# A change to a kernel

A Trainium2 kernel in raw Bass. Each change is traced through the code before it is run; then its result is given, and at the end why.

## The inputs

From the reference program:

~~~python
D_MODEL = 1024
BATCH = 1
SEQ = 256
DEPTH = 2
HEAD_DIM = 64
RET_HEADS = 4
RET_DK = 64
RET_DV = 128
DIL_HEADS = 4
SB_HEADS = 4
MIX_WIDTH = RET_HEADS * RET_DV + DIL_HEADS * HEAD_DIM + SB_HEADS * HEAD_DIM
IN_SIZES = (RET_HEADS * RET_DK, RET_HEADS * RET_DK, RET_HEADS * RET_DV, RET_HEADS * RET_DV,
            DIL_HEADS * HEAD_DIM, DIL_HEADS * HEAD_DIM, DIL_HEADS * HEAD_DIM,
            SB_HEADS * HEAD_DIM, SB_HEADS * HEAD_DIM, SB_HEADS * HEAD_DIM)
IN_WIDTH = sum(IN_SIZES)
D_FF = 2816
BLOCK = 128
RET_CHUNK = 128
WINDOWS = (128, 512, 2048)
DILATIONS = (1, 4, 16)
ROPE_THETA = 10000.0
ALPHA = (2.0 * DEPTH) ** 0.25
BETA = (8.0 * DEPTH) ** -0.25
LN_EPS = 1e-5
GN_EPS = 1e-6
FFN_RES = 0.5
N_MOD = 9
GRID_W = 64
CTX_LEN = 256
N_Q_HEADS = 8
N_KV_HEADS = 2
ATTN_WIDTH = N_Q_HEADS * HEAD_DIM
KV_WIDTH = N_KV_HEADS * HEAD_DIM
Q_BLOCK = 128
POOL_WINDOWS = (2, 4, 8, 16)
N_POOL_GROUPS = 4
POOL_GROUP_DIM = 128
CONV_WIDTH = D_MODEL
CONV_K = 3
def setup_inputs(seed=0):
    out = dict(first_inputs(seed))
    for name, value in second_inputs(seed + 1).items():
        if name != "x":
            out[name + "_2"] = value
    return out
def setup_inputs(seed=0):
    import zlib
    import numpy as np
    out = dict(_drawn_inputs(seed))
    spreads = {}
    factors = {'b_ada': 5.326,
     'ctx_2': 8.0,
     'c_ctx_2': 5.193,
     'b_mod_2': 8.0,
     'q_norm_g_2': 8.0,
     'k_norm_g_2': 8.0,
     'pool_scale_2': 8.0}
    for name, (base, spread) in spreads.items():
        noise = np.random.default_rng([zlib.crc32(name.encode()), seed]).standard_normal(out[name].shape)
        drawn = base * np.exp(spread * noise) if base else spread * noise
        out[name] = __import__('jax').numpy.asarray(drawn.astype(out[name].dtype))
    for name, factor in factors.items():
        out[name] = (out[name] * factor).astype(out[name].dtype)
    return out
~~~

## The kernel

This version passes the check below. Parts that the changes do not touch are left out, as marked.

~~~python
from contextlib import ExitStack
import numpy as np
import concourse.bass as bass
from concourse import mybir
F32 = mybir.dt.float32
R32 = mybir.dt.float32r
ALU = mybir.AluOpType
ACT = mybir.ActivationFunctionType
AX_X = mybir.AxisListType.X
P = 128
S = 256
TT = S // P
D = 1024
KC = D // P
FF = 2816
TILES = FF // P
STEP = 2 * P
PAIRS = (TILES - 2) // 4
LAYERS = 2
# ... lines 20 to 33 left out
MOD2 = 9 * LAYERS
# ... lines 35 to 41 stand in the diff
MIX_S = tuple(6 + u % 6 for u in range(MIX_IN_USES)) + (0, 1, 2, 6)
# ... lines 43 to 45 left out
HALVED = (1, 4, 6, 8)
# ... lines 47 to 54 stand in the diff
FEW_BANKS = (0, 1, 2, 3, 5, 6, 7, 0)
UT_TURNS = [0, 1, 3, 4, 5, 7, 9, 10, 11, 12]
# ... lines 57 to 62 stand in the diff
    def at(self, name, inst=0):
# ... lines 64 to 68 left out
def stack_constants():
# ... lines 70 to 101 left out
    row, col = np.repeat(np.arange(S // 64), 64).astype(f32), np.tile(np.arange(64), S // 64).astype(f32)
# ... lines 103 to 106 left out
    for g, w in enumerate((2, 4, 8, 16)):
        for q in range(S):
            lo, hi = max(q - w // 2, 0), min(q + w // 2, S)
# ... lines 110 to 117 left out
def build(nc, A, out):
    with ExitStack() as ctx:
        def sb(name, shape):
            return ctx.enter_context(nc.sbuf_tensor(name, shape, F32))
        def sem(name):
            return ctx.enter_context(nc.semaphore(name))
        def steps(name, names):
            return Steps(sem(name), names)
        ds = bass.ds
# ... lines 127 to 129 left out
        with nc.sbuf_tensor("below_parts", [P, 8, 2048], F32):
            with nc.sbuf_tensor("parts", [P, 19968], R32) as parts:
# ... lines 132 to 134 left out
        W = sb("W", [P, SLOTS, 2048])
# ... lines 136 to 138 left out
        qm = sb("qm", [P, 12, S])
# ... lines 140 to 145 stand in the diff
        gain_row = sb("gain_row", [P, D])
        mod_acc = sb("mod_acc", [P, D])
        mod_bias = sb("mod_bias", [P, 256])
        mod_out = sb("mod_out", [P, 256])
        first_row = [mod_out, mod_acc[:, 0:256]]
# ... lines 151 to 157 stand in the diff
        scale_c = sb("scale_c", [P, KC])
# ... lines 159 to 180 left out
        psum = ctx.enter_context(nc.psum_tensor("psum", [P, 8, 512], F32))
        def part(of, at, *shape):
            n = int(np.prod(shape))
            v = of[:, at:at + n]
            names = "abcd"[:len(shape)]
            if len(shape) > 1:
                v = v.rearrange(f"p ({' '.join(names)}) -> p {' '.join(names)}", **dict(zip(names[:-1], shape)))
            return v
# ... lines 189 to 191 left out
        silu_g = part(att_0, 0, 2, S)
        h_now = part(att_0, 512, 2, S)
# ... lines 194 to 199 left out
        h_hi = part(parts, 16384, 2, S)
        h_lo = part(parts, 16896, 2, S)
# ... lines 202 to 263 left out
        landed = [sem(f"landed{s}") for s in range(SLOTS)]
        spare_landed = [sem(f"spare_landed{s}") for s in range(SPARE)]
        first_landed = [sem(f"first_mod_landed{c}") for c in range(8)]
        mod_landed = [sem(f"mod_landed{s}") for s in range(2)]
        mod_freed = [sem(f"mod_freed{s}") for s in range(2)]
        bias_landed = sem("mod_bias_landed")
        odd_bias = sem("odd_mixer_bias_landed")
        zeroed = sem("zeroed")
        cond_sig = sem("cond_sigmoid")
        pe_mod = sem("mod_acc_summed")
        cond_made = sem("conditions")
        cond_set = sem("cond_now_set")
        mod_taken = sem("mod_taken")
        mod_stored = sem("mod_stored")
        hi_gu = sem("gate_up_high")
        hi_d = sem("down_high")
        lo_gu = sem("gate_up_low")
        lo_d = sem("down_low")
        u_low = sem("uT_low")
# ... lines 283 to 288 stand in the diff
        rows_landed = sem("gate_landed")
# ... lines 290 to 304 left out
        tr_act = sem("uT_half_act")
        tr_dve = sem("uT_half_dve")
# ... lines 307 to 337 left out
        e_dve = steps("expert_dve", ["h", "gT", "R"])
# ... lines 339 to 345 stand in the diff
                                     ("cin", range(SLOTS), 1), ("cout", range(4), 1),
# ... lines 347 to 358 left out
        def _(sp):
            def mod_bias_row(job, first=False):
                if not first:
                    sp.wait_ge(mod_taken, job)
                sp.dma_start(mod_bias[0:97:32, :], A["mod_b"][ds(job, 1), :].rearrange("a (h n) -> (a h) n", h=4)
                             ).then_inc(bias_landed, 16)
            def mix_bias_row(job, n):
                sp.wait_ge(mod_taken, job - 1 if n else job)
                sp.dma_start(mix_bias[n % 2][0:97:32, :], A["mod_b"][job:job + 1, :].rearrange("a (h n) -> (a h) n", h=4)
                             ).then_inc(odd_bias if n % 2 else bias_landed, 16)
            def chunk_of(job, c):
                return A["mod_w"][ds(job, 1), 256 * c:256 * c + 256, :].rearrange("a (k p) n -> p (a k) n", p=P)
            def mod_chunk(job, c, row=None):
                sp.wait_ge(mod_freed[c % 2], 2 * job + c // 2)
                if c == 3:
                    if row is None:
                        mod_bias_row(job)
                    else:
                        mix_bias_row(job, row)
                sp.dma_start(part(W_mod[:, c % 2, :], 0, 2, D), chunk_of(job, c)).then_inc(mod_landed[c % 2], 16)
            def first_chunk(b):
                sp.dma_start(part(first_mod[b], 0, 2, D), chunk_of(b // 4, b % 4)).then_inc(first_landed[b], 16)
            def last_first_chunks():
                first_chunk(6)
                sp.wait_ge(mod_freed[0], 1)
# ... lines 384 to 390 left out
            sp.dma_start(x_tok[:, :, :], A["x"].rearrange("(t p) d -> p t d", p=P)).then_inc(s_x, 16)
            def step_weights(l, k, parity, j, used, between=lambda: None):
                names = ("ffn1_w_gate", "ffn1_w_up", "ffn1_w_down") if k == 0 else ("ffn2_w_gate", "ffn2_w_up", "ffn2_w_down")
                b = 3 * ((parity + k) % 2)
                sp.wait_ge(lo_gu, used)
                for n in range(2):
                    src = A[names[n]][ds(l, 1), :, ds(j * STEP, STEP)]
                    sp.dma_start(part(W[:, b + n, :], 0, KC, STEP), src.rearrange("a (k p) n -> p (a k) n", p=P)
                                 ).then_inc(landed[b + n], 16)
                between()
                sp.wait_ge(lo_d, used)
                src = A[names[2]][ds(l, 1), ds(j * STEP, STEP), :]
                sp.dma_start(part(W[:, b + 2, :], 0, 2, D), src.rearrange("a (k p) n -> p (a k) n", p=P)
                             ).then_inc(landed[b + 2], 16)
            def ffn_stream(l, k):
                base = 1 + l * (2 * TILES) + k * TILES
                step_weights(l, k, 0, 0, max(base - 2, 1), last_first_chunks if (l, k) == (0, 0) else (lambda: None))
# ... lines 408 to 433 stand in the diff
                        last = u - 6 if u < MIX_IN_USES else s
                        sp.wait_ge(m_pe.s, m_pe.at(f"p{MIX_GROUPS[last // 2]}1", l))
                    if u < MIX_IN_USES:
                        g, half = MIX_GROUPS[u // 2], u % 2
                        src = A["w_in"][ds(l, 1), 512 * half:512 * half + 512, 512 * g:512 * g + 512]
                        dst = part(W[:, s, :], 0, 4, 512)
                    else:
                        r0 = 256 * (u - MIX_IN_USES)
                        src = A["w_out"][ds(l, 1), r0:r0 + 256, :]
                        dst = part(W[:, s, :], 0, 2, D)
# ... lines 444 to 449 stand in the diff
                    sp.wait_ge(lo_gu, 1 + FFN_TILES)
                    sp.wait_ge(lo_d, 1 + FFN_TILES)
                sp.dma_start(part(W[:, s, :], 0, KC, 256),
                             A["w_mix_in"][:, 256 * g:256 * g + 256].rearrange("(k p) n -> p k n", p=P)
                             ).then_inc(landed[s], 16)
            def rows_of(w, s, g):
                sp.dma_start(part(W[:, s, :], 0, 2, D), w[256 * g:256 * g + 256, :].rearrange("(k p) n -> p k n", p=P)
                             ).then_inc(landed[s], 16)
            for g in range(4):
                if g == 3:
                    sp.wait_ge(pe_down, 1 + FFN_TILES)
                rows_of(A["w_mix_out"], MIXOUT_S[g], g)
            gate_and_up = (A["w_exp_gate"], A["w_exp_up"])
            def pair_half(layer, e, n, pair, s):
                sp.dma_start(part(W[:, s, :], 0, 2, D), gate_and_up[n][layer, ds(e, 1), 2 * P * pair:2 * P * pair + 2 * P, :]
                             .rearrange("a (p j) n -> p (a j) n", j=2)).then_inc(landed[s], 16)
# ... lines 466 to 549 left out
        def _(pool):
# ... lines 551 to 613 left out
            for layer in range(LAYERS):
                row = MOD2 + 6 * layer + 5
# ... lines 616 to 633 left out
            for s in range(6, 10):
                row = MOD2 + 3 * (s - 6)
# ... lines 636 to 646 left out
        def _(pe):
# ... lines 648 to 652 left out
            def mod_quarter(job, done, c, bank=6, first=None):
                if c == 0:
                    if first is None:
                        pe.wait_ge(mod_taken, job)
                    pe.wait_ge(cond_set, done + 1)
                if first is None:
                    pe.wait_ge(mod_landed[c % 2], job * 32 + 16 * (c // 2 + 1 - 2 * FIRST_JOBS))
                else:
                    pe.wait_ge(first_landed[4 * job + c], 16)
                w = W_mod[:, c % 2, :] if first is None else first_mod[4 * job + c]
                for kk in range(2):
                    for q in range(4):
                        ins = pe.matmul(psum[32 * q:32 * q + 32, bank, 0:256], cond_now[:, 2 * c + kk, :],
                                        part(w, 0, 2, D)[:, kk, 256 * q:256 * q + 256],
                                        start=(c == 0 and kk == 0), stop=(c == 3 and kk == 1), skip_group_check=True)
                ins.then_inc(mod_freed[c % 2], 1)
            def mod_sum(job, bank=6, acc=mod_acc):
                pe.wait_ge(mod_freed[1], job * 2 + 2)
                pe.wait_ge(mod_taken, job)
                for q in range(4):
                    ins = pe.matmul(psum[32 * q:32 * q + 32, bank, 0:256], K["ones"][:, 0:32], acc[:, 256 * q:256 * q + 256],
                                    start=True, stop=True, skip_group_check=True)
                ins.then_inc(pe_mod, 1)
            def turn(src, ready):
# ... lines 677 to 707 left out
            def ffn(l, k):
                f0 = 1 + l * (2 * TILES) + k * TILES
# ... lines 710 to 723 left out
                def down_rows(t, tt, ns=range(3)):
                    for n in ns:
                        h_, w = passes[n]
# ... lines 727 to 731 left out
                def down_ready(t, i=0):
                    pe.wait_ge(lo_d, f0 + i * 4 + (t + 1))
                    pe.wait_ge(dve_h, f0 + i * 4 + (t + 1))
                def down(t, i=0):
                    down_ready(t, i)
                    down_rows(t, 0)
                    down_rows(t, 1).then_inc(pe_down, 1)
# ... lines 739 to 741 left out
                def four(i, last):
# ... lines 743 to 749 stand in the diff
                    four(i, False)
# ... lines 751 to 762 stand in the diff
                    for h in halves:
                        ins = pe.matmul(psum[:, 2 * t + h, :], src(kc)[:, P * t:P * t + P], w[:, kc % 2, 512 * h:512 * h + 512],
                                        start=(kc == order[0]), stop=(kc == order[-1]), skip_group_check=True)
                return ins
            def mixer(l):
                if l == 0:
# ... lines 769 to 775 stand in the diff
                    for kc in range(KC):
                        u = 2 * MIX_GROUPS.index(g) + kc // 4
                        s = slot(u) if kc % 4 == 0 else MIX_S[u]
                        ins = pe.matmul(psum[:, bank, :], uT[:, kc, P * t:P * t + P],
# ... lines 780 to 786 stand in the diff
                        for t in range(TT):
                            ins = pe.transpose(psum[:, bank, S * n + P * t:S * n + P * t + P],
                                               proj[:, t, col + P * hb:col + P * hb + P], ident[:, :])
                    ins.then_inc(m_pe.sig(f"qk{g}"), 1)
                def scores(b):
# ... lines 792 to 801 left out
                    ins.then_inc(m_pe.sig(f"A{b}"), 1)
# ... lines 803 to 855 left out
                heads_turned(4, 6)
# ... lines 857 to 863 stand in the diff
                scores(1)
# ... lines 865 to 868 left out
                scores(2)
# ... lines 870 to 876 stand in the diff
                pe.wait_ge(m_act.s, m_act.at("ev10", l))
# ... lines 878 to 880 left out
                pe.wait_ge(m_dve.s, m_dve.at("rot0", l))
# ... lines 882 to 888 stand in the diff
                scores(4)
# ... lines 890 to 903 left out
                def y_now(kc):
                    return y_back[:, kc - 4, :] if kc >= 4 else uT[:, kc, :]
                y_turned(4)
                y_turned(6)
                values(4)
# ... lines 909 to 915 stand in the diff
                pe.wait_ge(m_dve.s, m_dve.at("y", l))
                y_turned(0)
                y_turned(2)
# ... lines 919 to 925 stand in the diff
# ... lines 926 to 933 left out
            for job in range(FIRST_JOBS):
                pe.wait_ge(mod_taken, job + 1)
# ... lines 936 to 1216 left out
        def _(act):
            copy = ACT.Identity
            def mod_row(job, row=mod_out):
                act.wait_ge(mod_taken, job + 1)
                act.dma_start(mod_rows[ds(job, 1), :].rearrange("a (h n) -> (a h) n", h=4), row[0:97:32, :]
                              ).then_inc(mod_stored, 16)
            def turn_tiles(inst, s, split=False):
                act.wait_ge(tr_pe, inst * 4 + 3)
                for kc in range(KC // 2):
                    src = psum[:, 6, P * kc:P * kc + P]
# ... lines 1227 to 1233 left out
            def turn_first(inst, s):
                act.wait_ge(cols_ready, s + 1)
                for kc in range(KC // 2 if inst in SHARED_TURNS else KC):
                    if kc % 4 == 0:
                        act.wait_ge(tr_pe, inst * 4 + kc // 4 + 1)
                    src = psum[:, 4 + kc // 4, P * (kc % 4):P * (kc % 4) + P]
# ... lines 1240 to 1267 left out
            def high_gate_up(l, k, t, i=0):
                f0 = 1 + l * (2 * TILES) + k * TILES
# ... lines 1270 to 1273 left out
                act.wait_ge(pe_gu, f0 + i * 4 + (t - 1) if t else max(f0 - 1, 1))
# ... lines 1275 to 1277 left out
                ins.then_inc(hi_gu, 1)
            def ffn(l, k, then=None):
                f0 = 1 + l * (2 * TILES) + k * TILES
                def high_down(t, i=0):
                    b, n = weights(l, k, t, i)
                    if t % 2 == 0:
                        act.wait_ge(landed[b + 2], n)
                    act.wait_ge(pe_down, f0 + i * 4 + (t - 1) if t else f0)
                    act.activation(d_hi[:, t % 2, :], part(W[:, b + 2, :], 0, 2, D)[:, t % 2, :], copy
                                   ).then_inc(hi_d, 1)
                def silu(t, i=0):
                    act.wait_ge(pe_gu, f0 + i * 4 + (t + 1))
# ... lines 1290 to 1308 stand in the diff
            def mixer(l):
                if l == 0:
                    act.wait_ge(s_mixer_const, 16 * len(MIXER_ONLY))
                def evacuate(g, t, bank):
# ... lines 1313 to 1319 stand in the diff
                    act.wait_ge(m_pe.s, m_pe.at(f"qk{g}", l))
                    for hh in range(2):
                        rows_ = slice(64 * hh, 64 * hh + 64)
                        act.activation(qm[rows_, NH * kind + 2 * hb + hh, :], bk[rows_, 0:S], copy)
                    act.activation(kT[:, 2 * kind + hb, :], bk[:, S:2 * S], copy).then_inc(m_act.sig(f"qk{g}"), 1)
# ... lines 1325 to 1349 left out
                row_out(0)
                evacuate(5, 1, 5)
                row_out(1)
# ... lines 1353 to 1359 stand in the diff
                evacuate(1, 0, 0)
# ... lines 1361 to 1365 left out
                act.wait_ge(m_pe.s, m_pe.at("C2", l))
# ... lines 1367 to 1373 stand in the diff
                    ins = act.activation(y_back[:, 2 * b:2 * b + 2, :], part(psum[:, 6 + b, :], 0, 2, S), copy)
                ins.then_inc(tr_act, 1)
                act.drain()
                act.activation(proj[:, :, RG:RG + 512], proj[:, :, RG:RG + 512], ACT.Silu).then_inc(m_act.sig("silu_g"), 1)
# ... lines 1378 to 1386 left out
            for l in range(LAYERS):
# ... lines 1388 to 1395 left out
                mixer(l)
# ... lines 1397 to 1403 stand in the diff
            act.drain()
# ... lines 1405 to 1412 left out
            ins.then_inc(tr_act, 1)
# ... lines 1414 to 1416 left out
            for t in range(TT):
                act.wait_ge(m2_pe.s, m2_pe.at(f"c{t}"))
                act.activation(ctx_kv[:, t, :], psum[:, t, 0:256], copy).then_inc(m2_act.sig(f"c{t}"), 1)
# ... lines 1420 to 1504 left out
            for fb in range(KC):
# ... lines 1506 to 1513 left out
                act.activation(conv_b[:, fb % 2, :], bk[:, 0:S], copy).then_inc(cv_act.sig(f"f{fb}"), 1)
# ... lines 1515 to 1517 left out
                root(9, t)
        @block.vector
        def _(dve):
            mul, add, sub = ALU.mult, ALU.add, ALU.subtract
            def mod_blocks(job, done, b0, b1, acc=mod_acc):
                for b in range(b0, b1):
                    c, kk = b // 2, b % 2
                    if b:
                        dve.drain()
                    if kk == 0 or b == b0:
                        dve.wait_ge(mod_landed[c % 2], job * 32 + 16 * (c // 2 + 1 - 2 * FIRST_JOBS))
                    w = part(W_mod[:, c % 2, :], 0, 2, D)[:, kk, :]
                    col = cond[:, ds(job, 1), b:b + 1].rearrange("p a k -> p (a k)")
                    if b == 0:
                        dve.wait_ge(pe_mod, done + 1)
                        ins = dve.tensor_scalar(acc[:, :], w, col, None, mul)
                    else:
                        ins = dve.scalar_tensor_tensor(acc[:, :], w, col, acc[:, :], mul, add)
                    if kk:
                        ins.then_inc(mod_freed[c % 2], 1)
            def mod_row(job, ready, bank=6, row=None, bias=mod_bias, odd=0):
                dve.wait_ge(*ready)
                if bias is mod_bias:
                    dve.wait_ge(bias_landed, job * 16 + (16 - 16 * odd))
                else:
                    dve.wait_ge(odd_bias, 16 * odd)
                if row is None:
                    dve.wait_ge(mod_stored, job * 16)
                    row = mod_out
                dve.tensor_tensor(row[:, :], psum[:, bank, 0:256], bias[:, :], add).then_inc(mod_taken, 1)
# ... lines 1548 to 1560 left out
            def turn_tiles(inst, split=False):
# ... lines 1562 to 1569 left out
                for kc in range(KC // 2, KC):
                    src = psum[:, 7, P * (kc % 4):P * (kc % 4) + P]
# ... lines 1572 to 1676 left out
            def low_gate_up(l, k, t, i=0):
                f0 = 1 + l * (2 * TILES) + k * TILES
                b = 3 * ((t // 2 + k) % 2)
                dve.wait_ge(hi_gu, f0 + i * 4 + (t + 1))
                dve.wait_ge(pe_gu, f0 + i * 4 + (t - 1) if t else max(f0 - 1, 1))
# ... lines 1682 to 1685 left out
                ins.then_inc(lo_gu, 1)
            def ffn(l, k, then=None):
                f0 = 1 + l * (2 * TILES) + k * TILES
                s = 3 * l + 2 * k
                def low_down(t, i=0):
                    b = 3 * ((t // 2 + k) % 2)
                    dve.wait_ge(hi_d, f0 + i * 4 + (t + 1))
                    dve.wait_ge(pe_down, f0 + i * 4 + (t - 1) if t else f0)
                    dve.tensor_tensor(d_lo[:, t % 2, :], part(W[:, b + 2, :], 0, 2, D)[:, t % 2, :],
# ... lines 1695 to 1729 stand in the diff
                for t in range(TT):
# ... lines 1731 to 1740 left out
                    dve.tensor_tensor(x4[:, :, 0, :], a4[:, :, 0, :], b4[:, :, 0, :], sub)
# ... lines 1742 to 1754 stand in the diff
                    dve.wait_ge(m_act.s, m_act.at(f"ev{group}1", l))
                    rotate(l, kind, table)
                def heads(g, bank):
                    kind, hb = g // 2, g % 2
                    bk = psum[:, bank, :]
# ... lines 1760 to 1768 left out
                def maxima(b):
                    dve.wait_ge(m_pe.s, m_pe.at(f"A{b}", l))
# ... lines 1771 to 1811 left out
                def sticks(b):
                    dve.wait_ge(m_pe.s, m_pe.at(f"B{b}", l))
                    dve.tensor_tensor(att[b % 2], att[b % 2], pair(b), add).then_inc(m_dve.sig(f"s{b}"), 1)
# ... lines 1815 to 1822 left out
                def decayed(b):
                    dve.wait_ge(m_pe.s, m_pe.at(f"A{b}", l))
# ... lines 1825 to 1828 left out
                mixer_blocks(0)
# ... lines 1830 to 1849 stand in the diff
                stick_mask(1)
# ... lines 1851 to 1867 stand in the diff
                    for h in range(NH):
# ... lines 1869 to 1873 left out
                dve.tensor_scalar(rstd[:, :], mv[:, :, 1], GN_EPS, None, add).then_inc(m_dve.sig("gn_var"), 1)
# ... lines 1875 to 1877 left out
                for t in range(TT):
                    for h in range(NH):
                        n = NH * t + h
                        dve.tensor_scalar(y_tok[:, t, RDV * h:RDV * h + RDV], psum[:, 4 + t, RDV * h:RDV * h + RDV],
                                          mv[:, n, 0:1], rstd[:, n:n + 1], sub, mul)
                dve.drain()
                dve.wait_ge(m_act.s, m_act.at("silu_g", l))
                dve.tensor_tensor(y_tok[:, :, 0:512], y_tok[:, :, 0:512], proj[:, :, RG:RG + 512], mul).then_inc(m_dve.sig("y"), 1)
                for b in range(2):
# ... lines 1887 to 1894 stand in the diff
            dve.drain()
            for n, (a, b) in enumerate(((0, MOD2), (MOD2, CTX_ROW), (CTX_ROW, JOBS))):
                dve.tensor_copy(cond[:, a:b, :], cvec[:, 0, n, :].unsqueeze(1).to_broadcast([P, b - a, KC]))
# ... lines 1898 to 1906 left out
            for l in range(LAYERS):
                s = 3 * l
                turn_tiles(4 * l, split=True)
                if l == 0:
                    low_gate_up(0, 0, 1)
                    dve.wait_ge(mod_stored, 16 * FIRST_JOBS)
                ffn(l, 0)
                columns(s + 1, (tr_act, 4 * l + 2))
                norm(s, ((acc_t0, s + 1), (pe_down, l * (2 * TILES) + (1 + TILES))), ALPHA, 0.5, LN_EPS)
                turn_tiles(4 * l + 1)
                times_gain(s + 1)
# ... lines 1918 to 1924 stand in the diff
                ffn(l, 1, (1, 0) if l == 0 else None)
                if l == LAYERS - 1:
                    dve.engine_nop().then_inc(tr_dve, 1)
                columns(s + 3, (tr_act, 4 * l + 5))
# ... lines 1929 to 1993 left out
            def experts(layer):
                X = slice(0, EXPERTS)
# ... lines 1996 to 2005 left out
                src, dst = psum[X, 5, 0:S], route[X, 1, :]
                for r in range(CAP // 8):
# ... lines 2008 to 2011 left out
                    src, dst = dst, route[X, 1 + (r + 1) % 2, :]
# ... lines 2013 to 2114 left out
def kernel(**inputs):
# ... lines 2116 to 2132 left out
    mod_b = g["b_mod_2"].reshape(12, D)
# ... lines 2134 to 2150 left out
~~~

## The check

Each version is built for the chip and then run in the instruction-level simulator with its race detector on. The run must end, and the outputs must be finite and agree with the reference within bounds. A version can fail by a data race, a semaphore race, a deadlock, NaN or inf, wrong values, a read of memory that it has not written, or a refusal by the build. The simulator fills memory that was never written with NaN and refuses most reads of bytes that still belong to an earlier tile.

## Change 1, to the kernel above

~~~diff
--- before.py
+++ after.py
@@ -35,7 +35,9 @@
 CTX_ROW = MOD2 + 6 * LAYERS
 JOBS = CTX_ROW + 2
 FIRST_JOBS = 2
-JOBS_LAYER = 3 * PAIRS
+FFN_ROWS = PAIRS + 1
+MIX_ROWS = 3
+JOBS_LAYER = 2 * FFN_ROWS + MIX_ROWS
 assert FIRST_JOBS + LAYERS * JOBS_LAYER == JOBS
 MIX_IN_USES = IN_W * D // (P * 2048)
 MIX_USES = MIX_IN_USES + D * D // (P * 2048)
@@ -47,8 +49,9 @@
 ROUTER_TURNS = (10, 12)
 SHARED_TURNS = (0, 1, 4, 5, 11)
 PAIRED_COLUMNS = (7, 9)
-MIX_BANK = (3, 3, 3, 1, 6)
-MIX_CHUNKS = {2: (0, 2), 6: (2, 6), 8: (6, 10), 9: (10, 12), 10: (12, 14), 11: (14, 16), 12: (16, 18)}
+MIX_BANK = (3, 3, 1)
+MIX_CHUNKS = {2: (0, 2), 6: (2, 6), 8: (6, 8), 9: (8, 10), 10: (10, 12)}
+EXTRA_SLOT = 6
 SLOTS = 12
 SPARE = 8
 FEW = 2 * CAP
@@ -57,6 +60,12 @@
 ATT = [(DIL, 0), (STB, 0), (DIL, 1), (STB, 1), (RET, 0), (RET, 1)]
 def paired_rows(b):
     return slice(2 * P * (b // 2) + b % 2, 2 * P * (b // 2 + 1), 2)
+def ffn_job(l, k):
+    return l * JOBS_LAYER + FIRST_JOBS + k * (FFN_ROWS + MIX_ROWS)
+def mix_job(l):
+    return l * JOBS_LAYER + FIRST_JOBS + FFN_ROWS
+def odd_before(l, k):
+    return 3 * l + 2 * k
 class Steps:
     def __init__(self, sem, names):
         self.s, self.names, self.next = sem, list(names), 0
@@ -140,6 +149,7 @@
         x_tok = sb("x_tok", [P, TT, D])
         uT = sb("uT", [P, KC, S])
         y_tok = tmp
+        extra_acc = uT[:, 0:4, :].rearrange("p a b -> p (a b)")
         first_mod = [W_mod[:, 0, :], W_mod[:, 1, :]] + [W[:, s, :] for s in (6, 7, 3, 4, 5)] + [W_mod[:, 0, :]]
         gate_att = sb("gate_att", [P, 2, D])
         gate_row, att_0 = gate_att[:, 0, :], gate_att[:, 1, :]
@@ -151,7 +161,7 @@
         cond = sb("cond", [P, JOBS, KC])
         cond_now = sb("cond_now", [P, KC, 32])
         mix_bias = [mod_bias, cond_now[:, :, :].rearrange("p k n -> p (k n)")]
-        mix_acc = [mod_acc, att_0, mod_acc, mod_acc, mod_acc]
+        mix_acc = [mod_acc, att_0, mod_acc]
         cvec = sb("cvec_sb", [P, 2, 3, KC])
         ctx_mod = cvec[:, 0, 0:2, :]
         shift_c = sb("shift_c", [P, KC])
@@ -283,6 +293,9 @@
         pe_gu = sem("pe_gate_up")
         act_silu = sem("act_silu")
         dve_h = sem("dve_hidden")
+        h_made = sem("hidden_multiplied")
+        h_high = sem("hidden_high")
+        extra_freed = sem("extra_mod_chunk_summed")
         pe_down = sem("pe_down")
         cols_landed = sem("shift_scale_landed")
         cols_ready = sem("scale_plus_one")
@@ -339,7 +352,7 @@
         FFN_TILES = 2 * LAYERS * TILES
         MIXIN_S, MIXOUT_S = (7, 0, 6, 1, 2), (3, 4, 5, 8)
         STEPS = 2 * PAIRS + 1
-        LAYER_FILLS = [STEPS + 1] * 3 + [STEPS] * 3 + [3] + [2] * 5
+        LAYER_FILLS = [STEPS + 1] * 3 + [STEPS] * 3 + [3 + 8] + [2] * 5
         fills = [LAYERS * n for n in LAYER_FILLS]
         before = {}
         for phase, slots_, units in (("in", MIXIN_S, 1), ("out", MIXOUT_S, 1), ("moe0", range(SLOTS), EXPERTS),
@@ -408,26 +421,38 @@
                 if l == 0 and k == 0:
                     sp.wait_ge(mod_freed[1], 4)
                 if k == 1:
-                    for c in (2, 3):
-                        mod_chunk(l * JOBS_LAYER + (FIRST_JOBS + 2 * PAIRS - 1), c, PAIRS - 1)
                     sp.wait_ge(m_pe.s, m_pe.at("out", l))
-                with sp.Fori(0, PAIRS) as i:
+                def two_steps(i, last=False):
                     for r in range(2):
                         def chunk(c):
-                            mod_chunk(l * JOBS_LAYER + i + (FIRST_JOBS + 2 * PAIRS * k), c)
+                            mod_chunk(i + ffn_job(l, k), c)
                         step_weights(l, k, r + 1, i * 2 + (r + 1), base + i * 4 + 2 * r, lambda: chunk(2 * r))
                         chunk(2 * r + 1)
+                        if r == 0 and not last:
+                            sp.wait_ge(extra_freed, i + (4 * (2 * l + k) + 1))
+                            job = ffn_job(l, k) + PAIRS
+                            src = A["mod_w"][job:job + 1, ds(i * 256, 256), :]
+                            sp.dma_start(part(W[:, EXTRA_SLOT, :], 0, 2, D), src.rearrange("a (k p) n -> p (a k) n", p=P)
+                                         ).then_inc(landed[EXTRA_SLOT], 16)
+                with sp.Fori(0, PAIRS - 1) as i:
+                    two_steps(i)
+                sp.wait_ge(mod_taken, ffn_job(l, k))
+                job = ffn_job(l, k) + PAIRS
+                sp.dma_start(mix_bias[1][0:97:32, :], A["mod_b"][job:job + 1, :].rearrange("a (h n) -> (a h) n", h=4)
+                             ).then_inc(odd_bias, 16)
+                two_steps(PAIRS - 1, last=True)
             for l in range(LAYERS):
                 ffn_stream(l, 0)
                 def mix_chunks(first, end):
                     for n in range(first, end):
-                        mod_chunk(l * JOBS_LAYER + (FIRST_JOBS + PAIRS + n // 4), n % 4, n // 4)
+                        mod_chunk(mix_job(l) + n // 4, n % 4, n // 4)
                 for u in range(MIX_USES):
                     s = MIX_S[u]
                     if u in MIX_CHUNKS:
                         mix_chunks(*MIX_CHUNKS[u])
                     if u < 2:
                         sp.wait_ge(pn_x, l * 6 + 2)
+                        sp.wait_ge(extra_freed, 8 * l + 5)
                     elif u < 6:
                         sp.wait_ge(pe_down, l * (2 * TILES) + (1 + TILES))
                     elif s >= 6:
@@ -444,6 +469,7 @@
                     sp.dma_start(dst, src.rearrange("a (k p) n -> p (a k) n", p=P)).then_inc(landed[s], 16)
                 ffn_stream(l, 1)
             sp.wait_ge(m_pe.s, m_pe.at("out", LAYERS - 1))
+            sp.wait_ge(extra_freed, 8 * LAYERS + 1)
             for g in (2, 0, 1, 3, 4):
                 s = MIXIN_S[g]
                 if g == 1:
@@ -743,7 +769,7 @@
                     for t in range(1, 5):
                         gate_up(t + 1, i)
                         if t == 3:
-                            mod_sum(l * JOBS_LAYER + i + (FIRST_JOBS + 2 * PAIRS * k))
+                            mod_sum(i + ffn_job(l, k))
                         if t < 4 or not last:
                             down(t, i)
                 with pe.Fori(0, PAIRS - 1) as i:
@@ -751,12 +777,13 @@
                 four(PAIRS - 1, True)
                 down_ready(TILES - 2)
                 down_rows(TILES - 2, 0)
+                mod_sum(ffn_job(l, k) + PAIRS, acc=extra_acc)
                 down_rows(TILES - 2, 1, (0, 2))
                 down_ready(TILES - 1)
                 down_rows(TILES - 1, 0).then_inc(acc_t0, 1)
                 down_rows(TILES - 2, 1, (1,)).then_inc(pe_down, 1)
                 down_rows(TILES - 1, 1).then_inc(pe_down, 1)
-                pe.wait_ge(mod_taken, l * JOBS_LAYER + (FIRST_JOBS + PAIRS + 2 * PAIRS * k))
+                pe.wait_ge(mod_taken, ffn_job(l, k) + FFN_ROWS)
             def times_rows(src, at, t, blocks, order, halves=(0, 1)):
                 for kc in blocks:
                     w = part(W[:, at[kc // 2], :], 0, 2, D)
@@ -769,7 +796,7 @@
                     pe.wait_ge(s_mixer_const, 16 * len(MIXER_ONLY))
                 def slot(u):
                     s = MIX_S[u]
-                    n = STEPS // 2 + 2 if s < 3 else MIX_S[:u + 1].count(s)
+                    n = STEPS // 2 + 2 if s < 3 else MIX_S[:u + 1].count(s) + (4 if s == EXTRA_SLOT else 0)
                     pe.wait_ge(landed[s], (l * LAYER_FILLS[s] + n) * 16)
                     return s
                 def project(g, t, bank):
@@ -780,7 +807,7 @@
                                         part(W[:, s, :], 0, 4, 512)[:, kc % 4, :], start=(kc == 0), stop=(kc == KC - 1))
                     ins.then_inc(m_pe.sig(f"p{g}{t}"), 1)
                 def row_sum(n):
-                    mod_sum(l * JOBS_LAYER + (FIRST_JOBS + PAIRS + n), MIX_BANK[n], mix_acc[n])
+                    mod_sum(mix_job(l) + n, MIX_BANK[n], mix_acc[n])
                 def heads_turned(g, bank):
                     kind, hb = g // 2, g % 2
                     for n, col in enumerate((QCOL[kind], KCOL[kind])):
@@ -857,7 +884,6 @@
                 pe.wait_ge(m_dve.s, m_dve.at("qk3", l))
                 heads_turned(5, 7)
                 scores(0)
-                row_sum(2)
                 project(0, 1, 1)
                 pe.wait_ge(m_act.s, m_act.at("qk4", l))
                 pe.wait_ge(m_dve.s, m_dve.at("qk5", l))
@@ -870,7 +896,7 @@
                 second(1)
                 pe.wait_ge(m_act.s, m_act.at("ev01", l))
                 project(1, 1, 1)
-                pe.wait_ge(mod_taken, l * JOBS_LAYER + (FIRST_JOBS + 2 * PAIRS - 2))
+                pe.wait_ge(mod_taken, mix_job(l) + 2)
                 values(1)
                 scores(3)
                 second(2)
@@ -882,7 +908,7 @@
                 heads_turned(0, 4)
                 heads_turned(1, 5)
                 pe.wait_ge(m_act.s, m_act.at("ev11", l))
-                row_sum(3)
+                row_sum(2)
                 second(3)
                 pe.wait_ge(m_act.s, m_act.at("qk0", l))
                 pe.wait_ge(m_dve.s, m_dve.at("qk1", l))
@@ -909,7 +935,7 @@
                 values(5)
                 order = (4, 5, 6, 7, 0, 1, 2, 3)
                 at = {u: slot(MIX_IN_USES + u) for u in range(4)}
-                pe.wait_ge(mod_taken, l * JOBS_LAYER + (FIRST_JOBS + 2 * PAIRS - 1))
+                pe.wait_ge(mod_taken, mix_job(l) + 3)
                 pe.wait_ge(tr_act, l * 4 + 4)
                 times_rows(y_now, at, 0, (4, 5, 6, 7), order)
                 times_rows(y_now, at, 1, (4, 5), order)
@@ -919,7 +945,6 @@
                 times_rows(y_now, at, 1, (6, 7), order)
                 pe.wait_ge(tr_dve, l * 4 + 4)
                 times_rows(y_now, at, 0, (0, 1, 2, 3), order).then_inc(acc_t0, 1)
-                row_sum(4)
                 times_rows(y_now, at, 1, (0, 1, 2, 3), order, (0,)).then_inc(acc_half, 1)
                 times_rows(y_now, at, 1, (0, 1, 2, 3), order, (1,)).then_inc(m_pe.sig("out"), 1)
             for job in range(FIRST_JOBS):
@@ -1290,19 +1315,28 @@
                     if t >= 1:
                         act.wait_ge(dve_h, f0 + i * 4 + (t - 1))
                     act.activation(silu_g[:, t % 2, :], psum[:, 4 + t % 2, 0:S], ACT.Silu).then_inc(act_silu, 1)
+                def high_hidden(t, i=0):
+                    act.wait_ge(h_made, f0 + i * 4 + t)
+                    if t >= 2:
+                        act.wait_ge(pe_down, f0 + i * 4 + (t - 1))
+                    act.activation(h_hi[:, t % 2, :], h_now[:, t % 2, :], copy).then_inc(h_high, 1)
                 high_down(0)
                 silu(0)
+                high_hidden(0)
                 with act.Fori(0, PAIRS) as i:
                     for t in range(1, 5):
                         high_gate_up(l, k, t + 1, i)
                         high_down(t, i)
                         silu(t, i)
+                        high_hidden(t, i)
                         if t == 4:
-                            mod_row(l * JOBS_LAYER + i + (FIRST_JOBS + 2 * PAIRS * k))
+                            mod_row(i + ffn_job(l, k))
                 high_down(TILES - 1)
                 if then is not None:
                     high_gate_up(*then, 0)
                 silu(TILES - 1)
+                high_hidden(TILES - 1)
+                mod_row(ffn_job(l, k) + PAIRS)
                 if then is not None:
                     high_gate_up(*then, 1)
                 roots_next()
@@ -1313,7 +1347,7 @@
                     act.wait_ge(m_pe.s, m_pe.at(f"p{g}{t}", l))
                     act.activation(proj[:, t, 512 * g:512 * g + 512], psum[:, bank, :], copy).then_inc(m_act.sig(f"ev{g}{t}"), 1)
                 def row_out(n):
-                    mod_row(l * JOBS_LAYER + (FIRST_JOBS + PAIRS + n))
+                    mod_row(mix_job(l) + n)
                 def heads(g, bank):
                     kind, hb = g // 2, g % 2
                     bk = psum[:, bank, :]
@@ -1353,7 +1387,6 @@
                 evacuate(0, 0, 0)
                 heads(4, 6)
                 exps(0)
-                row_out(2)
                 evacuate(0, 1, 1)
                 logs(1)
                 p_turned(0)
@@ -1367,7 +1400,7 @@
                 evacuate(2, 0, 0)
                 heads(0, 4)
                 stick(3)
-                row_out(3)
+                row_out(2)
                 evacuate(2, 1, 0)
                 for b in range(2):
                     act.wait_ge(tr_pe, (l * 4 + 2) * 4 + b + 1)
@@ -1397,7 +1430,6 @@
                 for t in range(2):
                     high_gate_up(l, 1, t)
                 norm_turn(3 * l + 2, 4 * l + 3, split=True)
-                mod_row(l * JOBS_LAYER + (FIRST_JOBS + 2 * PAIRS - 1))
                 ffn(l, 1, (1, 0) if l == 0 else None)
             act.wait_ge(ctx_cols, 32)
             act.activation(ctx_mod[:, 1, :], ctx_mod[:, 1, :], copy, bias=K["ones"][:, 0:1])
@@ -1695,35 +1727,57 @@
                                       d_hi[:, t % 2, :].bitcast(F32), sub).then_inc(lo_d, 1)
                 def hidden(t, i=0):
                     dve.wait_ge(act_silu, f0 + i * 4 + (t + 1))
-                    if t >= 1:
+                    dve.tensor_tensor(h_now[:, t % 2, :], silu_g[:, t % 2, :], psum[:, 4 + t % 2, S:2 * S], mul).then_inc(h_made, 1)
+                def low_hidden(t, i=0):
+                    dve.wait_ge(h_high, f0 + i * 4 + t)
+                    if t >= 2:
                         dve.wait_ge(pe_down, f0 + i * 4 + (t - 1))
-                    h_, hi, lo = h_now[:, t % 2, :], h_hi[:, t % 2, :], h_lo[:, t % 2, :]
-                    dve.tensor_tensor(h_, silu_g[:, t % 2, :], psum[:, 4 + t % 2, S:2 * S], mul)
-                    dve.drain()
-                    dve.tensor_copy(hi, h_)
-                    dve.drain()
-                    dve.tensor_tensor(lo, h_, hi.bitcast(F32), sub).then_inc(dve_h, 1)
+                    dve.tensor_tensor(h_lo[:, t % 2, :], h_now[:, t % 2, :], h_hi[:, t % 2, :].bitcast(F32), sub).then_inc(dve_h, 1)
                 low_down(0)
                 if s:
                     times_gain(s)
                 hidden(0)
-                with dve.Fori(0, PAIRS) as i:
+                low_hidden(0)
+                def four(i, last=False):
+                    job, done = i + ffn_job(l, k), i + (ffn_job(l, k) - FIRST_JOBS)
                     for t in range(1, 5):
                         low_gate_up(l, k, t + 1, i)
                         low_down(t, i)
                         hidden(t, i)
-                        job = l * JOBS_LAYER + i + (FIRST_JOBS + 2 * PAIRS * k)
-                        done = l * JOBS_LAYER + i + 2 * PAIRS * k
                         if t < 4:
-                            mod_blocks(job, done, 3 * t - 3, min(3 * t, KC))
+                            mod_blocks(job, done, 3 * t - 3, 3 * t - 2)
+                            low_hidden(t, i)
+                            mod_blocks(job, done, 3 * t - 2, min(3 * t, KC))
                         else:
-                            mod_row(job, (pe_mod, done + 2), odd=2 * l + 2 * k)
+                            mod_row(job, (pe_mod, done + 2), odd=odd_before(l, k))
+                            if not last:
+                                extra_block(i, 0)
+                            low_hidden(t, i)
+                            if not last:
+                                extra_block(i, 1)
+                def extra_block(i, kk):
+                    job = ffn_job(l, k) + PAIRS
+                    w = part(W[:, EXTRA_SLOT, :], 0, 2, D)[:, kk, :]
+                    col = cond[:, job, ds(i * 2 + kk, 1)]
+                    if kk == 0:
+                        dve.wait_ge(landed[EXTRA_SLOT], (i + (l * LAYER_FILLS[EXTRA_SLOT] + 7 * k + 1)) * 16)
+                    dve.drain()
+                    ins = dve.scalar_tensor_tensor(extra_acc, w, col, extra_acc, mul, add)
+                    if kk:
+                        ins.then_inc(extra_freed, 1)
+                dve.memset(extra_acc, 0.0)
+                with dve.Fori(0, PAIRS - 1) as i:
+                    four(i)
+                four(PAIRS - 1, last=True)
                 low_down(TILES - 1)
                 if s:
                     plus_bias(s)
                 if then is not None:
                     low_gate_up(*then, 0)
                 hidden(TILES - 1)
+                low_hidden(TILES - 1)
+                job = ffn_job(l, k) + PAIRS
+                mod_row(job, (pe_mod, job - FIRST_JOBS + 2), 6, None, mix_bias[1], 3 * l + 2 * k + 1)
                 if then is not None:
                     low_gate_up(*then, 1)
             def rotate(l, kind, table):
@@ -1742,13 +1796,13 @@
                     ins = dve.tensor_tensor(x4[:, :, 1, :], a4[:, :, 1, :], b4[:, :, 1, :], add)
                 ins.then_inc(m_dve.sig(f"rot{table}"), 1)
             def mixer_row(l, n):
-                job = l * JOBS_LAYER + (FIRST_JOBS + PAIRS + n)
-                mod_row(job, (pe_mod, job - FIRST_JOBS + 2), MIX_BANK[n], None, mix_bias[n % 2], 2 * l + (n + 1) // 2)
+                job = mix_job(l) + n
+                mod_row(job, (pe_mod, job - FIRST_JOBS + 2), MIX_BANK[n], None, mix_bias[n % 2], 3 * l + 1 + (n + 1) // 2)
             def mixer(l):
                 if l == 0:
                     dve.wait_ge(s_mixer_const, 16 * len(MIXER_ONLY))
                 def mixer_blocks(n, first=0, end=KC):
-                    job = l * JOBS_LAYER + (FIRST_JOBS + PAIRS + n)
+                    job = mix_job(l) + n
                     mod_blocks(job, job - FIRST_JOBS - (1 if n in (1, 2) else 0), first, end, mix_acc[n])
                 def rotated(table, kind, group):
                     dve.drain()
@@ -1830,20 +1884,17 @@
                 rotated(1, DIL, 3)
                 mixer_blocks(1)
                 mixer_row(l, 0)
-                mixer_blocks(2, 0, 4)
                 mixer_row(l, 1)
                 heads(3, 7)
-                mixer_blocks(2, 4, 8)
                 heads(5, 7)
                 maxima(0)
-                mixer_row(l, 2)
                 weighted(0)
-                mixer_blocks(3, 0, 2)
+                mixer_blocks(2, 0, 2)
                 neg_abs(1)
                 rotated(0, RET, 0)
-                mixer_blocks(3, 2, 4)
+                mixer_blocks(2, 2, 4)
                 keeps(1)
-                mixer_blocks(3, 4, 6)
+                mixer_blocks(2, 4, 6)
                 maxima(2)
                 sticks(1)
                 dil_out(0)
@@ -1851,17 +1902,16 @@
                 weighted(2)
                 stick_out(1)
                 neg_abs(3)
-                mixer_blocks(3, 6, 8)
+                mixer_blocks(2, 6, 8)
                 keeps(3)
                 dil_out(2)
                 heads(1, 5)
-                mixer_row(l, 3)
+                mixer_row(l, 2)
                 sticks(3)
                 decayed(4)
                 stick_mask(3)
                 decayed(5)
                 stick_out(3)
-                mixer_blocks(4, 0, 4)
                 plus_bias(3 * l + 1)
                 dve.wait_ge(m_pe.s, m_pe.at("C5", l))
                 for t in range(TT):
@@ -1887,8 +1937,7 @@
                     dve.wait_ge(tr_pe, (l * 4 + 2) * 4 + b + 3)
                     ins = dve.tensor_copy(uT[:, 2 * b:2 * b + 2, :], part(psum[:, 6 + b, :], 0, 2, S))
                 ins.then_inc(tr_dve, 1)
-                mixer_blocks(4, 4, KC)
-            for sem_ in (hi_gu, hi_d, lo_gu, lo_d, pe_gu, pe_down, act_silu, dve_h, tr_act, tr_dve, pe_mod):
+            for sem_ in (extra_freed, hi_gu, hi_d, lo_gu, lo_d, pe_gu, pe_down, act_silu, dve_h, tr_act, tr_dve, pe_mod):
                 dve.engine_nop().then_inc(sem_, 1)
             dve.wait_ge(cond_sig, 1)
             dve.tensor_tensor(cvec[:, 0, :, :], cvec[:, 0, :, :], cvec[:, 1, :, :], mul)
@@ -1918,7 +1967,6 @@
                 mixer(l)
                 for t in range(2):
                     low_gate_up(l, 1, t)
-                mixer_row(l, 4)
                 columns(s + 2, (tr_act, 4 * l + 3))
                 norm(s + 1, ((acc_t0, s + 2), (acc_half, l + 1), (m_pe.s, m_pe.at("out", l))), ALPHA, 1.0, LN_EPS)
                 turn_tiles(4 * l + 3, split=True)
~~~

### Trace

1. The hunks, in order.
- Constants: FFN_ROWS = 6, MIX_ROWS = 3, JOBS_LAYER = 2*6+3 = 15. PAIRS = (22-2)//4 = 5, so the total is unchanged. MIX_BANK and MIX_CHUNKS shrink, and EXTRA_SLOT = 6.
- Helpers ffn_job, mix_job and odd_before are added.
- `extra_acc` is a view of uT[:, 0:4, :], 1024 floats. mix_acc loses two entries.
- Semaphores h_made, h_high and extra_freed are added. LAYER_FILLS[6] goes from 3 to 11.
- SP: `two_steps` adds a DMA into W slot 6 for the first four trips, and a bias DMA on odd_bias is added before the last trip. The mixer has three rows, u < 2 also waits on extra_freed, and a final extra_freed wait is added.
- PE: job numbers change, an extra `mod_sum` on bank 6 reads extra_acc, the closing mod_taken wait changes, slot() adds 4 for slot 6, and row_sum(3) and row_sum(4) go.
- ACT: high_hidden now makes h_hi, an extra mod_row is stored, and the row_out calls are renumbered.
- DVE: `hidden` is split with low_hidden, extra_block, memset and an extra mod_row are added, mixer rows are renumbered, and extra_freed gets a starting increment.

2. Job numbers for layer 0. ffn_job(0,0) = 2, so trips i = 0..4 take jobs 2..6 and the extra row is job 7. mix_job(0) = 8 gives 8, 9, 10. ffn_job(0,1) = 11 gives 11..15 plus extra 16. ffn_job(1,0) = 17. The ranges tile 2..31, and the assert 2 + 2*15 == JOBS holds in value as before. No job overlaps another.

3. Does the split of hidden keep h_now, h_hi and h_lo ordered? h_made reaches 1 after hidden(0), and `act.wait_ge(h_made, f0 + i * 4 + t)` asks 1 + 0 = 1. At t = 21 it asks 1+16+5 = 22, the 22nd increment. For k = 1, f0 = 23 and the 23rd increment is hidden(0). h_high follows the same count, rightly with no starting nop. hidden(t) rewrites h_now[t%2] only after DVE has passed low_hidden(t-1), so ACT's read for t-2 is done. h_hi is rewritten after `pe_down >= f0+i*4+(t-1)`: for t = 2 that is 2, the nop plus down(0). That closes h_hi; h_lo carries the same wait on DVE.

4. Does slot 6 still hold a first-row chunk when the extra DMA lands? first_mod[2] is W slot 6, read by PE for job 0, chunk 2. The first extra DMA follows mod_chunk(2, 1), whose `sp.wait_ge(mod_freed[1], 2*2+0)` asks 4, which needs job 1 chunk 3 done on PE. The Trainium skill says matmuls complete in program order, so the read is finished. `extra_freed` asks 1, 2, 3, 4 on i = 0..3, against the nop plus each block pair. landed[6] is asked at 16, 32, 48, 64. For k = 1 of layer 0 the base is (0+7+1)*16: 4 extra and 3 mixer fills precede, so 8 is right. Slot 6 in the mixer asks count + 4, also right.

5. Is uT free for extra_acc? The memset follows hidden(0), which needs the silu of tile 0 and so the first gate and up products. The lines of the split that read uT, and gate_up's operands, are partly left out. The accumulations are each preceded by `dve.drain()`, and the fifth trip has none. The last accumulation precedes job 6's mod_blocks on DVE, an in-order engine.

6. Bias for the extra row: odd_bias is raised once in this FFN, once in the mixer (n = 1) and once in the second FFN. DVE asks 3l+2k+1 = 1 for the extra row, 3l+1+1 = 2 for mixer row 1, and 3 for k = 1. `bias_landed` asks job*16 + 16 - 16*odd: job 8 gives 144 - 16 = 128, against eight increments (jobs 0..6 and 8). These counts account for the job that does not use the ordinary bias row. Do the chunk counters account for it as well?

7. Increments of mod_freed[1]. The two first jobs add 2 each on PE: 4. Each ordinary job adds 2 through `mod_blocks`, whose line is `if kk: ins.then_inc(mod_freed[c % 2], 1)`. Jobs 2..6 bring it to 4 + 10 = 14. The extra job 7 is summed by extra_block, whose line is `ins.then_inc(extra_freed, 1)`; it leaves mod_freed alone. The starting nop list holds extra_freed but no mod_freed.

8. Waits on it. After down_rows(TILES - 2, 0), PE runs `mod_sum(ffn_job(l, k) + PAIRS, acc=extra_acc)`, that is mod_sum(7). Its unchanged first line is `pe.wait_ge(mod_freed[1], job * 2 + 2)`: 7*2 + 2 = 16. The value is 14. For job 6 the same line asks 14, which is met, so the first FFN runs up to here.

9. Can some later job raise it to 16? SP's next user is mix_chunks at u = 2, mod_chunk(8, 0): `sp.wait_ge(mod_freed[0], 2 * job + c // 2)` asks 16, and mod_freed[0] is also at 4 + 10 = 14. SP would stop there too. It may stop sooner at u = 0 on pn_x, which awaits the norm after this FFN. DVE's only further source is mod_blocks for job 8, after the extra mod_row, which waits on `pe_mod >= 7 - 2 + 2 = 7`. pe_mod holds the nop plus sums for jobs 2..6, 6 in all, until mod_sum(7) runs. So DVE waits for PE and PE waits for DVE.

10. Check of the landed side: mod_blocks(8, ...) asks mod_landed[0] >= 256 + 16*(1-4) = 208, thirteen fills, while jobs 2..6 and the first chunk of 8 supply eleven (176). The same missing job appears again, so the mixer would not proceed even past PE's wait. Could a left-out line add the increments? The diff adds none for the extra job, and in the passing kernel two per job exactly meets every wait (mod_chunk(2,0) asks 4, holding 4), leaving no surplus.

11. The remaining places. mod_taken before PE's sum asks 7, and jobs 0..6 give 7, fine. mod_stored for the extra row asks 7*16, matched by seven stored rows. ACT waits for mod_taken 8 in its extra mod_row and stalls behind DVE. The removed mixer rows take their waits with them consistently; mixer row 2 uses bank 1 and mod_acc after row 1.

12. Weighing: the handoffs of h_now, slot 6 and odd_bias close by number. The extra job is counted by job index in mod_freed and mod_landed but never increments either. PE's wait for 16 against 14 is certain on every schedule, at the end of the first FFN, before any output. The forecast is a deadlock of PE on mod_freed[1], with DVE on pe_mod.

Verdict before the run: it deadlocks (chance of passing: 4 in 100).

### Result

The version deadlocked.

~~~text
DeadlockException: Deadlock detected!
simulate(): machine quiescent with 5 timeline(s) still parked — deadlock:
  Core 0: PE waits for DVE, DVE waits for PE.
  The program has branches, so an instruction said to be still to come may never run.
  Core 0: PE is stuck at I-1981 (EventSemaphore, just before kernel.py:699): mod_freed1 (Sem137) is 14 and must be >= 16. DVE I-8410 (TensorScalarPtr, kernel.py:1567) would add 1, but comes 45 instructions after I-8353, where DVE is stuck; 23 more instructions would add to it.
  Core 0: DVE is stuck at I-8353 (EventSemaphore, just before kernel.py:1579): mod_acc_summed (Sem142) is 6 and must be >= 7. PE I-1985 (Matmult, kernel.py:699) would add 1, but comes 4 instructions after I-1981, where PE is stuck; 15 more instructions would add to it.
  Core 0: ACT is stuck at I-7030 (DMACopy, kernel.py:1246): mod_taken (Sem145) is 7 and must be >= 8. DVE I-8354 (TensorTensor, kernel.py:1579) would add 1, but comes 1 instruction after I-8353, where DVE is stuck; 15 more instructions would add to it.
  Core 0: PL is stuck at I-1051 (DMACopy, kernel.py:608): x_times_gain (Sem165) is 0 and must be >= 1. DVE I-8399 (TensorTensor, kernel.py:1623) would add 1, but comes 37 instructions after I-8353, where DVE is stuck; 8 more instructions would add to it.
  Core 0: SP is stuck at I-194 (DMACopy, kernel.py:391): mod_freed0 (Sem136) is 14 and must be >= 16. DVE I-8405 (TensorScalarPtr, kernel.py:1567) would add 1, but comes 41 instructions after I-8353, where DVE is stuck; 23 more instructions would add to it.
~~~

## Trying a fix

Steps 7 to 10 found it: PE's mod_freed1, 14 against 16, and SP's mod_freed0, 14 against 16, both miss job 7's two increments. A repair can supply these per extra row, and lower the mod_landed waits by 32 per skipped job.

~~~diff
--- before.py
+++ after.py
@@ -1552,5 +1552,5 @@
         def _(dve):
             mul, add, sub = ALU.mult, ALU.add, ALU.subtract
-            def mod_blocks(job, done, b0, b1, acc=mod_acc):
+            def mod_blocks(job, done, b0, b1, acc=mod_acc, skipped=0):
                 for b in range(b0, b1):
                     c, kk = b // 2, b % 2
@@ -1558,5 +1558,5 @@
                         dve.drain()
                     if kk == 0 or b == b0:
-                        dve.wait_ge(mod_landed[c % 2], job * 32 + 16 * (c // 2 + 1 - 2 * FIRST_JOBS))
+                        dve.wait_ge(mod_landed[c % 2], job * 32 + 16 * (c // 2 + 1 - 2 * (FIRST_JOBS + skipped)))
                     w = part(W_mod[:, c % 2, :], 0, 2, D)[:, kk, :]
                     col = cond[:, ds(job, 1), b:b + 1].rearrange("p a k -> p (a k)")
@@ -1746,7 +1746,7 @@
                         hidden(t, i)
                         if t < 4:
-                            mod_blocks(job, done, 3 * t - 3, 3 * t - 2)
+                            mod_blocks(job, done, 3 * t - 3, 3 * t - 2, skipped=2 * l + k)
                             low_hidden(t, i)
-                            mod_blocks(job, done, 3 * t - 2, min(3 * t, KC))
+                            mod_blocks(job, done, 3 * t - 2, min(3 * t, KC), skipped=2 * l + k)
                         else:
                             mod_row(job, (pe_mod, done + 2), odd=odd_before(l, k))
@@ -1770,4 +1770,6 @@
                     four(i)
                 four(PAIRS - 1, last=True)
+                for n in range(4):
+                    dve.engine_nop().then_inc(mod_freed[n % 2], 1)
                 low_down(TILES - 1)
                 if s:
@@ -1804,5 +1806,5 @@
                 def mixer_blocks(n, first=0, end=KC):
                     job = mix_job(l) + n
-                    mod_blocks(job, job - FIRST_JOBS - (1 if n in (1, 2) else 0), first, end, mix_acc[n])
+                    mod_blocks(job, job - FIRST_JOBS - (1 if n in (1, 2) else 0), first, end, mix_acc[n], 2 * l + 1)
                 def rotated(table, kind, group):
                     dve.drain()
~~~

Four DVE increments per FFN bring both mod_freed counts to 16 after job 6's chunks and all extra blocks, so mod_sum(7) reads a finished extra_acc. Job 8 then asks 176 of mod_landed[0], and job 11 asks 272, seventeen fills. The increments follow real ones on the same engine, so no chunk is released early. The mixer and second FFN have not yet run, and a second fault there, or a left-out wait, is the remaining risk. Chance of passing: 80 in 100.

The patched version passed the check.

The run confirms that the deadlock is gone and that the mixers and later FFNs finish with these counts; the patched version was not run on a chip. It cures the fault: the four nops follow `four(PAIRS - 1, last=True)`, after every extra block, and the extra row stays. Given up is that a `mod_freed` count always means a summed chunk. `mod_quarter` keeps the unadjusted `mod_landed` target, should it serve a job after an extra row.

## Why change 1 failed

The rule comes from the code: a target computed from a job index needs the increments of every job that it counts, made by the job or in its place. Before the change every job after the first two was loaded by `mod_chunk` and summed by `mod_blocks`, which supplied the increments of `mod_landed` and `mod_freed`, so index and count agreed. The extra row's DMA raises `landed[EXTRA_SLOT]` and `extra_block` raises `extra_freed` instead.

A chip would hang too (not run): nothing can meet PE's wait, and the Trainium skill's page "Debugging Trainium Hangs" names unsatisfiable semaphore waits as a cause of hangs.

The trace in hindsight. The trace's forecast was right; steps 7 to 9 decided it.

Step 9 has one false aside: "pn_x, which awaits the norm after this FFN". SP is parked at `mod_freed0` asking 16, which is `mod_chunk(8, 0)` at u = 2, so the `pn_x` waits at u = 0 and 1 had already passed.

Step 10's second shortfall, 208 asked against 176 supplied, is real by the code but was not reached in the failing run; the patched version asks 256+16*(1-6) = 176. Step 5 rested on left-out lines about who reads `uT`. The deadlocked run did not settle that; the patched version ran to the end under the race detector with the same `extra_acc`, which settles it for the check.

To carry over. When a change gives one job in a numbered series its own semaphore, recompute every wait on the old semaphores that takes its target from the job index, on the producing, consuming and loading engines alike, or supply the increments that the job no longer makes.
